# A change to a kernel

A Trainium2 kernel in raw Bass. Each change is traced through the code before it is run; then its result is given, and at the end why.

## The inputs

From the reference program:

~~~python
D_MODEL = 1024
BATCH = 1
SEQ = 1024
DEPTH = 1
DEC_BATCH = 8
DEC_SEQ = 16
PAST_LEN = 512
CHUNK = 64
N_META = 16
HEAD_DIM = 64
FOX_HEADS = 8
SWA_HEADS = 8
SWA_KV_HEADS = 2
WINDOW = 128
WINDOW_CHUNKS = WINDOW // CHUNK
SWA_BUF = min(WINDOW, PAST_LEN)
D_FF = 4 * D_MODEL
ROPE_THETA = 10000.0
Q_BLOCK = 128
EPS = 1e-6
FORGET_BIAS_INIT = 3.0
FOX_W = FOX_HEADS * HEAD_DIM
SWA_QW = SWA_HEADS * HEAD_DIM
SWA_KVW = SWA_KV_HEADS * HEAD_DIM
IN_SIZES = (FOX_W, FOX_W, FOX_W, FOX_HEADS, SWA_QW, SWA_KVW, SWA_KVW, D_MODEL, D_MODEL)
D_IN = sum(IN_SIZES)
kernel_name = "fox_swa_sink_meta_streaming_encoder_step"
_drawn_inputs = setup_inputs
def setup_inputs(seed: int = 0) -> dict:
    key = jax.random.key(seed)
    ks = jax.random.split(key, 20)
    nrm = lambda k, shape, scale: jax.random.normal(k, shape, jnp.float32) * scale
    return {
        'x_prompt': nrm(ks[0], (BATCH, SEQ, D_MODEL), 1.0),
        'x_sample': nrm(ks[1], (DEC_BATCH, DEC_SEQ, D_MODEL), 1.0),
        'cache_fox_k': nrm(ks[2], (DEPTH, DEC_BATCH, PAST_LEN, FOX_HEADS, HEAD_DIM), 1.0),
        'cache_fox_v': nrm(ks[3], (DEPTH, DEC_BATCH, PAST_LEN, FOX_HEADS, HEAD_DIM), 1.0),
        'cache_fox_logf': jax.nn.log_sigmoid(FORGET_BIAS_INIT + nrm(ks[4], (DEPTH, DEC_BATCH, PAST_LEN, FOX_HEADS), 1.0)),
        'cache_swa_k': nrm(ks[5], (DEPTH, DEC_BATCH, SWA_BUF, SWA_KV_HEADS, HEAD_DIM), 1.0),
        'cache_swa_v': nrm(ks[6], (DEPTH, DEC_BATCH, SWA_BUF, SWA_KV_HEADS, HEAD_DIM), 1.0),
        'meta_tokens': nrm(ks[7], (N_META, D_MODEL), 1.0),
        'w_in': nrm(ks[8], (DEPTH, D_MODEL, D_IN), D_MODEL ** -0.5),
        'b_forget': FORGET_BIAS_INIT + nrm(ks[9], (DEPTH, FOX_HEADS), 0.1),
        'attn_sinks': nrm(ks[10], (DEPTH, SWA_HEADS), 0.5),
        'w_o_fox': nrm(ks[11], (DEPTH, FOX_W, D_MODEL), FOX_W ** -0.5),
        'w_o_swa': nrm(ks[12], (DEPTH, SWA_QW, D_MODEL), SWA_QW ** -0.5),
        'w_out': nrm(ks[13], (DEPTH, D_MODEL, D_MODEL), D_MODEL ** -0.5),
        'g_pre_mix': 1.0 + nrm(ks[14], (DEPTH, D_MODEL), 0.05),
        'g_post_mix': 1.0 + nrm(ks[15], (DEPTH, D_MODEL), 0.05),
        'g_pre_mlp': 1.0 + nrm(ks[16], (DEPTH, D_MODEL), 0.05),
        'g_post_mlp': 1.0 + nrm(ks[17], (DEPTH, D_MODEL), 0.05),
        'w_up': nrm(ks[18], (DEPTH, D_MODEL, D_FF), D_MODEL ** -0.5),
        'w_down': nrm(ks[19], (DEPTH, D_FF, D_MODEL), D_FF ** -0.5),
    }
def setup_inputs(seed=0):
    import zlib
    import numpy as np
    out = dict(_drawn_inputs(seed))
    spreads = {}
    factors = {'attn_sinks': 8.0}
    for name, (base, spread) in spreads.items():
        noise = np.random.default_rng([zlib.crc32(name.encode()), seed]).standard_normal(out[name].shape)
        drawn = base * np.exp(spread * noise) if base else spread * noise
        out[name] = __import__('jax').numpy.asarray(drawn.astype(out[name].dtype))
    for name, factor in factors.items():
        out[name] = (out[name] * factor).astype(out[name].dtype)
    return out
~~~

## The kernel

This version passes the check below. Parts that the changes do not touch are left out, as marked.

~~~python
from contextlib import ExitStack
import concourse.bass as bass
from concourse import mybir
P = 128
F32 = mybir.dt.float32
F32R = mybir.dt.float32r
ALU = mybir.AluOpType
ACT = mybir.ActivationFunctionType
AX_X = mybir.AxisListType.X
D = 1024
KT = D // P
META, SEQ, STREAMS, NEW = 16, 1024, 8, 16
# ... lines 13 to 15 left out
TOK = SEQ + SAMPLE
NT = META + TOK
KEYS = META + SEQ
S0 = KEYS
HEADS, DH = 8, 64
FOX_W = HEADS * DH
DFF = 4 * D
EPS = 1e-6
SCALE = DH ** -0.5
BIG = 1e30
COL_QA, COL_KA, COL_VA, COL_F = 0, FOX_W, 2 * FOX_W, 3 * FOX_W
# ... lines 27 to 30 left out
CHUNK_ALL = [(0, 400), (400, 784), (784, 1168)]
CHUNK_TOK = [(META + 384 * c, META + 384 * c + 384) for c in range(3)]
TT = TOK // P
# ... lines 34 to 39 left out
U_F = 0
# ... lines 41 to 43 left out
ITEMS = 64
# ... lines 45 to 83 left out
NORM_R = 20
TURN, V_ROUND, K_ROUND, HI = {}, {}, {}, {}
def number_rounds():
    r, hi = NORM_R, 0
# ... lines 88 to 111 left out
class Unit:
    def __init__(self, b, per=0, it=0):
        self.n = b + per * it if per else b
        self.slot = b % 2
        self.nth = b // 2 + (per // 2) * it if per else b // 2
def layer(nc, I, O, scratch):
    o_scr, sig_scr, h_scr = scratch
    keep = ExitStack()
    with keep:
        def sb(name, shape, dt=F32, ctx=keep):
            return ctx.enter_context(nc.sbuf_tensor(name, shape, dt))
        def sem(name):
            return keep.enter_context(nc.semaphore(name))
        gb = [keep.enter_context(nc.psum_tensor(f"gb{c}", [P, 512], F32)) for c in range(3)]
        sc = [keep.enter_context(nc.psum_tensor(f"sc{c}", [P, 512], F32)) for c in range(2)]
        tp = [keep.enter_context(nc.psum_tensor(f"tp{c}", [P, 512], F32)) for c in range(2)]
        po = keep.enter_context(nc.psum_tensor("po", [P, 512], F32))
        dn = [sc[0], sc[1], tp[0], tp[1]]
        hb = [po, gb[2]]
        raw = [sb(f"raw{s}", [P, 1024]) for s in range(2)]
        wh = [sb(f"wh{s}", [P, 1024], F32R) for s in range(2)]
        wl = [sb(f"wl{s}", [P, 1024], F32R) for s in range(2)]
        ident = sb("ident", [P, P])
        ident_r = sb("ident_r", [P, P], F32R)
# ... lines 136 to 139 left out
        small = sb("small", [P, 160])
        mx, nm, ssum, rinv = small[:, 0:12], small[:, 12:16], small[:, 16:20], small[:, 20:24]
        bf = small[0:8, 34:35]
        sinkb, sinkrow, nsink = small[:, 36:44], small[:, 44:45], small[:, 24:32]
        ssq, var, rv, rstd = small[:, 48:60], small[:, 60:72], small[:, 72:84], small[:, 84:96]
# ... lines 145 to 151 left out
        xt = [sb(f"xt{t}", [P, D], ctx=A1) for t in range(10)]
        gpre = sb("gpre", [P, D], ctx=A1)
# ... lines 154 to 174 left out
        lz, le, lw_, ll, ld = (sb(f"lf{c}", [8, NT], ctx=A0) for c in range(5))
        lone, cum_lf = sb("lone", [8, KEYS], ctx=A0), sb("cum_lf", [8, KEYS], ctx=A0)
# ... lines 177 to 181 left out
        PTl = sb("PTl", [P, 18 * P], F32R, A2)
# ... lines 183 to 246 left out
        yacc = sb("yacc", [P, TT * D], ctx=B3)
# ... lines 248 to 250 left out
        Mk.close()
        E1 = ExitStack()
        hend = sb("hend", [P, TT * D], ctx=E1)
# ... lines 254 to 259 stand in the diff
        Ml3 = Ml[:, :].rearrange("p (k n) -> p k n", k=KT)
        Oh3 = Oh[:, :].rearrange("p (k n) -> p k n", k=KT)
        Ol3 = Ol[:, :].rearrange("p (k n) -> p k n", k=KT)
        raw_full = [sem(f"raw_full{s}") for s in range(2)]
        w_hi, w_lo, w_part, w_half = sem("w_hi"), sem("w_lo"), sem("w_part"), sem("w_half")
        gemm_done = sem("gemm_done")
        bank_free = [sem(f"bank_free{c}") for c in range(3)]
        tp_full = sem("tp_full")
        tp_free = [sem(f"tp_free{s}") for s in range(2)]
        tp_hi = sem("tp_hi")
        sc_full, sc_free = sem("sc_full"), sem("sc_free")
# ... lines 271 to 276 stand in the diff
        zero_s, one_set, tail_zero = sem("zero_s"), sem("one_set"), sem("tail_zero")
        q_kept, k_kept, v_kept = sem("q_kept"), sem("k_kept"), sem("v_kept")
        q_zero, vm_zero, meta_lo = sem("q_zero"), sem("vm_zero"), sem("meta_lo")
# ... lines 280 to 304 left out
        def cols_of(w, c0, reg=None, step=0):
            v = w.rearrange("(k p) n -> p k n", p=P)
            cs_ = bass.ds(reg * step + c0, P) if step else slice(c0, c0 + P)
            return [(lambda d: d[:, 0:4, :], v[:, 0:4, cs_]), (lambda d: d[:, 4:8, :], v[:, 4:8, cs_])]
# ... lines 309 to 314 left out
        def load(sp, U, parts):
            if not isinstance(U.n, int) or U.n >= 2:
                sp.wait_ge(w_lo, U.n - 1)
            dst = raw[U.slot][:, :].rearrange("p (k n) -> p k n", k=KT)
            for part, src in parts:
                sp.dma_start(part(dst), src).then_inc(raw_full[U.slot], 16)
        def hi(act, U, used=None):
            act.wait_ge(raw_full[U.slot], U.nth * 32 + 32)
            if not isinstance(U.n, int) or U.n >= 2:
                act.wait_ge(gemm_done, U.n * 3 - 3 if used is None else used)
            nc.scalar.activation(wh[U.slot][:, :], raw[U.slot][:, :], ACT.Copy).then_inc(w_hi, 1)
        def hi_half(act, U, x):
            if x == 0:
                act.wait_ge(raw_full[U.slot], U.nth * 32 + 32)
                act.wait_ge(gemm_done, U.n * 3 - 3)
            nc.scalar.activation(wh[U.slot][:, 512 * x:512 * x + 512], raw[U.slot][:, 512 * x:512 * x + 512],
                                 ACT.Copy).then_inc((w_half, w_hi)[x], 1)
        def lo(pool, U):
            pool.wait_ge(w_hi, U.n + 1)
            for x in range(4):
                q = slice(256 * x, 256 * x + 256)
                nc.gpsimd.tensor_tensor(wl[U.slot][:, q], raw[U.slot][:, q], wh[U.slot][:, q].bitcast(F32),
                                        ALU.subtract).then_inc(w_lo if x == 3 else w_part, 1)
        def gemm(pe, U, c, cols, between=()):
            if c == 0:
                pe.wait_ge(w_lo, U.n + 1)
            if not isinstance(U.n, int) or U.n > 0:
                pe.wait_ge(bank_free[c], U.n)
            a, b = cols
            for k in range(KT):
                ws = slice(k * P, (k + 1) * P)
                for j, (w_, x_) in enumerate(((wh, Xh3), (wl, Xh3), (wh, Xl3))):
                    last = nc.tensor.matmul(gb[c][:, 0:b - a], w_[U.slot][:, ws], x_[:, k, a:b],
                                            start=(k == 0 and j == 0), stop=(k == KT - 1 and j == 2))
                if k % 2 and k // 2 < len(between) and k < KT - 1:
                    between[k // 2]()
            last.then_inc(gemm_done, 1)
            for f in between[KT // 2 - 1:]:
                f()
        def apart(eng):
            eng.wait_ge(cst_in, 16)
# ... lines 356 to 362 stand in the diff
        XCOL = [0] + [META + P * t for t in range(9)]
# ... lines 364 to 388 stand in the diff
                if t:
# ... lines 390 to 417 stand in the diff
            y, t1, t2, w = rstd[:, a:b], nt1[:, a:b], nt2[:, a:b], var[:, a:b]
            nc.vector.tensor_tensor(t1, y, y, ALU.mult).then_inc(x_chain, 1)
            v.wait_ge(x_chain, base + 1)
            nc.vector.tensor_tensor(t2, t1, w, ALU.mult).then_inc(x_chain, 1)
            v.wait_ge(x_chain, base + 2)
            nc.vector.tensor_scalar(t1, t2, -0.5, 1.5, ALU.mult, ALU.add).then_inc(x_chain, 1)
            v.wait_ge(x_chain, base + 3)
# ... lines 425 to 456 stand in the diff
            pe.wait_ge(id_in, 16)
            def turn(t):
# ... lines 459 to 476 stand in the diff
                self.n = b + per * it if per else b
                self.half = b // 2 + (per // 2) * it if per else b // 2
        def later(base, d):
            return Count(base[0] + d, base[1], base[2])
        def positive(x):
            return not isinstance(x, int) or x > 0
        def round_fill(pe, R, blocks, n=P, m=P):
            if positive(R.half):
                pe.wait_ge(tp_free[R.slot], R.half)
            for j, src in enumerate(blocks):
                last = nc.tensor.transpose(four(tp[R.slot])[0:n, j, 0:m], src, ident[0:m, 0:m])
            last.then_inc(tp_full, 1)
        def round_read(eng, R):
            eng.wait_ge(tp_free[R.slot], R.half + 1)
        def rounds_read(eng, Rs):
            last = [(R.slot, at(eng, R.half + 1)) for R in list({R.slot: R for R in Rs}.values())]
            apart(eng)
            for slot, n in last:
                eng.wait_ge(tp_free[slot], n)
        def chunk_slot(pe, C):
            if positive(C.n) and not (isinstance(C.n, int) and C.n < 2):
                pe.wait_ge(sc_free, C.n - 1)
            return sc[C.slot]
        def part(t, reg, size, c0=0):
            if isinstance(reg, int):
                return t[:, c0 + reg * size:c0 + reg * size + size]
            return t[:, bass.ds(reg * size + c0, size)]
        def ahead(U):
# ... lines 505 to 539 stand in the diff
            sp.dma_start(cum_rows[0:HEADS, 0:KEYS], cum_lf[:, :]).then_inc(cum_out, 16)
        def ckb_load(sp, H):
            if H >= 2:
                sp.wait_ge(sc_free, FOX_CH[8 * H - 8])
            sp.wait_ge(cum_out, 16)
            sp.dma_start(ckb[H % 2][:, :], cum_rows[H:H + 1, 0:KEYS].to_broadcast([P, KEYS])).then_inc(ckb_in[H % 2], 16)
        def parts_of(m):
            w = I["w_in"]
            if m == U_KB:
                return cols_of(w, COL_KB)
            if m == U_VB:
                return cols_of(w, COL_VB)
# ... lines 552 to 565 left out
        def fill_pe(pe, fill, units, s, a, b):
            first = sum(fill[:s])
            for n in range(first + a, first + b):
# ... lines 569 to 571 left out
                if c == 0 and k == 0:
                    pe.wait_ge(w_lo, m + 1)
                if k == 0:
                    pe.wait_ge(bank_free[c], m)
                ws = slice(k * P, (k + 1) * P)
                nc.tensor.matmul(gb[c][:, 0:x1 - x0], wh[U.slot][:, ws], Xh3[:, k, x0:x1], start=(k == 0), stop=False)
                nc.tensor.matmul(gb[c][:, 0:x1 - x0], wl[U.slot][:, ws], Xh3[:, k, x0:x1], start=False, stop=False)
                last = nc.tensor.matmul(gb[c][:, 0:x1 - x0], wh[U.slot][:, ws], Xl3[:, k, x0:x1],
                                        start=False, stop=(k == KT - 1))
                if k == KT - 1:
                    last.then_inc(gemm_done, 1)
        def unit_kept(eng, m):
            for c in range(3):
                eng.wait_ge(bank_free[c], m + 1)
        def q_keep(act, m, c, p):
            a, b = CHUNK_ALL[c]
            if c == 0 and p >= 2:
# ... lines 589 to 594 stand in the diff
            a, b = CHUNK_ALL[c]
            if c == 0 and p >= 1:
                v.wait_ge(k_kept, p)
                v.wait_ge(k_hi, 2 * p)
                v.wait_ge(tp_full, K_ROUND[p - 1][-1] + 1)
            gemm_wait(v, Unit(m), c)
            nc.vector.tensor_copy(nB[:, a:b], gb[c][:, 0:b - a]).then_inc(bank_free[c], 1)
        def v_keep(v, m, c, p):
            a, b = CHUNK_ALL[c]
# ... lines 604 to 606 left out
            gemm_wait(v, Unit(m), c)
            nc.vector.tensor_copy(nC[:, a:b], gb[c][:, 0:b - a]).then_inc(bank_free[c], 1)
        def vb_keep(v, c):
# ... lines 610 to 613 left out
            gemm_wait(v, Unit(U_VB), c)
            nc.vector.tensor_copy(nA[1][:, a:b], gb[c][:, 0:b - a]).then_inc(bank_free[c], 1)
        def gate_act(act, U, c, g):
            if c == 0 and positive(g):
                act.wait_ge(sig_out, g * 16)
            gemm_wait(act, U, c)
            nc.scalar.activation(sig[:, 384 * c:384 * c + 384], gb[c][:, 0:384], ACT.Tanh,
                                 scale=0.5).then_inc(bank_free[c], 1)
        def gate_store(sp, U, g):
            n = at(sp, U.n + 1)
            apart(sp)
            for c in range(3):
                sp.wait_ge(bank_free[c], n)
# ... lines 627 to 629 left out
        def rope_act(act, U, c, m, scale):
            a, b = CHUNK_ALL[c]
            gemm_wait(act, U, c)
            if positive(m):
                act.wait_ge(rope_b, m)
            for h in range(4):
                o = h ^ 1
                nc.scalar.activation(sh[32 * h:32 * h + 32, 0:b - a], gb[c][32 * o:32 * o + 32, 0:b - a],
                                     ACT.Copy, scale=scale).then_inc(rope_sh, 1)
        sh0 = u[1][:, 512:912]
        def rope_copy_act(act, U, c, m, scale):
            a, b = CHUNK_ALL[c]
            gemm_wait(act, U, c)
            if m > 6:
                act.wait_ge(rope_mv, 64 * (m - 6))
            nc.scalar.activation(sh0[:, 0:b - a], gb[c][:, 0:b - a], ACT.Copy, scale=scale).then_inc(rope_sh, 1)
# ... lines 646 to 667 left out
        def q_split_act(act, M, y):
            p, h, c0 = M // 4, M % 4 // 2, META + 512 * (M % 2)
# ... lines 670 to 676 left out
        def q_split_dve(v, M):
            p, h, c0 = M // 4, M % 4 // 2, META + 512 * (M % 2)
# ... lines 679 to 703 left out
        def fox_scores_pe(pe, n, between=None):
# ... lines 705 to 844 left out
        def fox_pe(pe):
            for s in range(STEPS):
# ... lines 847 to 850 left out
                at_ = 0
                turns = len(TURN[n]) if 0 <= n < ITEMS else 0
                for j in range(min(turns, 2)):
                    fox_turn_pe(pe, n, j)
                if s % 8 == 7 and s < ITEMS:
                    at_ = 2
                if s < ITEMS:
                    fox_scores_pe(pe, s, lambda: fill_pe(pe, FOX_FILL, FOX_FILL_UNITS, s, 0, 2))
                if turns == 3:
                    m = min(at_ + 1, fill)
                    fill_pe(pe, FOX_FILL, FOX_FILL_UNITS, s, at_, m)
                    at_ = m
                    fox_turn_pe(pe, n, 2)
                if p < 4 and t in (2, 3):
                    for r in ((0, 1) if t == 2 else (2,)):
                        m = min(at_ + 2, fill)
                        fill_pe(pe, FOX_FILL, FOX_FILL_UNITS, s, at_, m)
                        at_ = m
# ... lines 869 to 1101 left out
        def qb_split_act(act, M, y):
            u_, c0, h = M // 4, META + 2 * P * (M % 4), y // 2
# ... lines 1104 to 1110 left out
        def qb_split_dve(v, M, h):
            u_, c0 = M // 4, META + 2 * P * (M % 4)
# ... lines 1113 to 1585 left out
        def sg_load(sp, s, f, reg=None):
# ... lines 1587 to 1626 left out
        def mix_pe(pe, M, y, c):
# ... lines 1628 to 1631 left out
            for k in range(4):
                ws = slice((4 * y + k) * P, (4 * y + k + 1) * P)
# ... lines 1634 to 1665 left out
        def mix_tile_dve(v, M, between=None):
# ... lines 1667 to 1720 left out
        def out_hi(act, k):
# ... lines 1722 to 1731 left out
            nc.scalar.activation(out_hl(k, True)[0], out_raw(k)[:, :], ACT.Copy).then_inc(wo_hi, 1)
        def out_lo(eng, tt, k):
            if k == 0:
                eng.wait_ge(w_hi, U_OUT + 1)
                tt(out_hl(k, True)[1], out_raw(k)[:, :], out_hl(k, True)[0].bitcast(F32), ALU.subtract).then_inc(w_lo, 1)
                return
            eng.wait_ge(wo_hi, k)
            tt(out_hl(k, True)[1], out_raw(k)[:, :], out_hl(k, True)[0].bitcast(F32), ALU.subtract).then_inc(wo_lo[k % 2], 1)
        def out_move_act(act):
            act.wait_ge(w_lo, U_OUT + 1)
            nc.scalar.activation(out_hl(0, False)[0], out_hl(0, True)[0], ACT.Copy).then_inc(wo_moved, 1)
        def out_move_dve(v):
            nc.vector.tensor_copy(out_hl(0, False)[1], out_hl(0, True)[1]).then_inc(wo_moved, 1)
        def out_pe(pe, tiles):
# ... lines 1746 to 1750 left out
            for k in range(KT):
                if 0 in tiles:
                    if k == 0:
                        pe.wait_ge(w_lo, U_OUT + 1)
# ... lines 1755 to 1760 left out
                for t in tiles:
                    ts = slice(P * t, P * t + P)
# ... lines 1763 to 1770 left out
        def out_turn(pe, t):
            pe.wait_ge(hn_done, t + 1)
            for h in range(2):
                if t:
                    pe.wait_ge(hT_free[h], t)
                for j in range(4):
                    last = nc.tensor.transpose(four(hb[h])[:, j, :], xr[t % 2][:, P * (4 * h + j):P * (4 * h + j) + P], ident[:, :])
                last.then_inc(hT_full, 1)
        stat = small[:, 48:160]
        class Link:
            def __init__(self, at):
                self.at = at
            def do(self, v, ins):
# ... lines 1784 to 1790 stand in the diff
            link.do(v, nc.vector.tensor_scalar(w, ss, 1.0 / D, EPS, ALU.mult, ALU.add))
            nc.vector.reciprocal(r, w).then_inc(rv_done, 1)
        def norm_newton(v, y, w, t1):
            link.do(v, nc.vector.tensor_tensor(t1, y, y, ALU.mult))
            link.do(v, nc.vector.tensor_tensor(t1, t1, w, ALU.mult))
            link.do(v, nc.vector.tensor_scalar(t1, t1, -0.5, 1.5, ALU.mult, ALU.add))
            link.do(v, nc.vector.tensor_tensor(y, y, t1, ALU.mult))
        def st(c, t, n=1):
            return stat[:, 16 * (t % 2) + c:16 * (t % 2) + c + n]
        def out_act_a(act, t):
# ... lines 1801 to 1811 left out
            nc.scalar.activation(st(4, t), st(3, t), ACT.Sqrt).then_inc(sq_done, 1)
        def out_act_b(act, t):
# ... lines 1814 to 1817 left out
            nc.scalar.activation(st(11, t), st(10, t), ACT.Sqrt).then_inc(sq_done, 1)
        def stored(eng):
            eng.wait_ge(h_out[0], 16 * (TT // 2 + 1))
            eng.wait_ge(h_out[1], 16 * (TT // 2))
        def out_dve_a(v, t):
            if t == 0:
                for h in range(2):
                    v.wait_ge(dn_full, h + 1)
# ... lines 1826 to 1832 stand in the diff
            for h in range(2):
                hs = slice(512 * h, 512 * h + 512)
                if t == 0:
                    v.wait_ge(dn_kept, 2)
                    nc.vector.scalar_tensor_tensor(tb[0][:, hs], tb[0][:, hs], st(4, t), gpost[:, hs],
                                                   ALU.mult, ALU.mult).then_inc(dn_free, 1)
                    continue
                nc.vector.scalar_tensor_tensor(tb[t % 2][:, hs], dn[(2 * t + h) % 4][:, :], st(4, t), gpost[:, hs],
                                               ALU.mult, ALU.mult).then_inc(dn_free, 1)
        def out_pool(pool, t):
            pool.wait_ge(dn_free, 2 * t + 2)
            pool.wait_ge(xr_in[t % 2], 16 * (t // 2 + 1))
            nc.gpsimd.tensor_tensor(tb[t % 2][:, :], tb[t % 2][:, :], xr[t % 2][:, :], ALU.add).then_inc(h_done, 1)
# ... lines 1846 to 1852 stand in the diff
        UP_B = U_MIX + 16
        DB = 2 * TT
        WB = U_OUT + 1
        def mlp_unit(g, j, down):
            return Unit(U_MLP + 2 * j + down, 2 * GRP, g)
        def mlp_sp_early(sp, j):
            if j == 0:
                sp.wait_ge(wo_lo[1], 3)
            else:
                sp.wait_ge(w_lo, WB + 1)
            U = mlp_unit(0, j, 0)
            dst = raw[U.slot][:, :].rearrange("p (k n) -> p k n", k=KT)
            for part_, src in cols_of(I["w_up"], P * j):
                sp.dma_start(part_(dst), src).then_inc(raw_full[U.slot], 16)
        def mlp_sp(sp, g):
            first = isinstance(g, int) and g == 0
            order = ((2, 0), (0, 1), (1, 1), (3, 0), (2, 1), (3, 1)) if first else [(j, d) for j in range(GRP) for d in (0, 1)]
            for j, down in order:
# ... lines 1871 to 1875 left out
                    else:
                        sp.wait_ge(w_lo, g * GRP + (WB + j))
# ... lines 1878 to 1881 left out
                    for part_, src in parts:
                        sp.dma_start(part_(dst), src).then_inc(raw_full[U.slot], 16)
# ... lines 1884 to 1895 left out
        def mlp_hi(act, g, j, down):
            U = mlp_unit(g, j, down)
            act.wait_ge(raw_full[U.slot], U.nth * 32 + 32)
            if down:
                act.wait_ge(dn_full, g * 18 + DB)
                act.wait_ge(hT_full, 2 * TT)
                if isinstance(g, int) and g == 0:
                    stored(act)
                nc.scalar.activation(dh[:, D * j:D * j + D], raw[U.slot][:, :], ACT.Copy).then_inc(d_hi, 1)
# ... lines 1905 to 1917 left out
        def mlp_up_pe(pe, g, j, c):
# ... lines 1919 to 1925 left out
            for k in range(KT):
                ws = slice(P * k, P * k + P)
# ... lines 1928 to 1940 left out
        def mlp_up_dve(v, g, j, c):
# ... lines 1942 to 1948 left out
            nc.vector.tensor_tensor(Ul[:, us], rl2, Uh[:, us].bitcast(F32), ALU.subtract).then_inc(u_lo, 1)
# ... lines 1950 to 1966 left out
        def mlp_down_dve(v, g, t, h):
# ... lines 1968 to 1977 left out
            nc.vector.tensor_tensor(ys, dn[q % 3][:, :], ys, ALU.add).then_inc(dn_free, 1)
        def end_sp(sp):
            sp.wait_ge(gemm_done, OUT_G + 12 * NGRP)
            stored(sp)
            sp.dma_start(gend[:, :], I["g_post_mlp"].to_broadcast([P, D])).then_inc(g3_in, 16)
            for t in range(TT):
                sp.dma_start(hend[:, D * t:D * t + D], h_scr[P * t:P * t + P, :]).then_inc(x_in[t], 16)
# ... lines 1985 to 1987 left out
            sp.wait_ge(y_out, 16 * TT)
        def end_act(act, t):
            if t == 0:
                act.wait_ge(gemm_done, OUT_G + 12 * NGRP)
            else:
                act.wait_ge(sq_b, TT + t)
# ... lines 1994 to 1996 left out
            act.wait_ge(rv_done, 2 * TT + t + 1)
            nc.scalar.activation(stat[:, 62 + t:63 + t], stat[:, 52 + t:53 + t], ACT.Sqrt).then_inc(sq_done, 1)
        def end_dve(v, t):
# ... lines 2000 to 2006 stand in the diff
            nc.vector.scalar_tensor_tensor(yt, yt, one(62), gend[:, :], ALU.mult, ALU.mult).then_inc(yn_done, 1)
            if t % 2:
                v.wait_ge(yn_done, t + 1)
                v.wait_ge(x_in[t], 48 if t < 8 else 32)
                nc.vector.tensor_tensor(yt, yt, ht, ALU.add).then_inc(y_done[1], 1)
        def end_pool(pool):
            for t in range(0, TT, 2):
                yt, ht = yacc[:, D * t:D * t + D], hend[:, D * t:D * t + D]
                pool.wait_ge(yn_done, t + 1)
                pool.wait_ge(x_in[t], 48 if t < 8 else 32)
                nc.gpsimd.tensor_tensor(yt, yt, ht, ALU.add).then_inc(y_done[0], 1)
        block = keep.enter_context(nc.Block())
        def attention_done(eng):
            eng.wait_ge(kb_out, 16 * 7)
            for x in range(2):
                eng.wait_ge(o_out[x], 16 * 8)
            eng.wait_ge(qb_kept, 8)
        @block.sync
        def _(sp):
# ... lines 2026 to 2044 left out
            with sp.Fori(0, 3) as it:
                for s in range(2):
                    M = Mix(it, s)
                    load(sp, ahead(M.U), mix_parts(2 + s, it))
# ... lines 2049 to 2051 left out
            mlp_sp(sp, 0)
            with sp.Fori(1, NGRP) as g:
                mlp_sp(sp, g)
            end_sp(sp)
# ... lines 2056 to 2066 stand in the diff
                hi(act, Unit(n))
                if n == 4:
                    k_split_act(act, 0)
            fox_act(act)
# ... lines 2071 to 2076 left out
            hi(act, ahead(Sam(3, 1).U))
# ... lines 2078 to 2095 left out
            nc.scalar.activation(small[:, 156:157], ident[:, 0:1], ACT.Sqrt).then_inc(root_table, 1)
# ... lines 2097 to 2123 left out
                        mlp_hi(act, g, j + 1, 1)
            groups(act, group)
            for t in range(TT):
                end_act(act, t)
# ... lines 2128 to 2140 stand in the diff
            fox_dve(v)
            pre_dve(v)
            swa_dve(v)
            attention_done(v)
# ... lines 2145 to 2186 left out
            def group(g):
# ... lines 2188 to 2191 left out
                for t in range(TT):
                    for h in range(2):
                        mlp_down_dve(v, g, t, h)
                    if isinstance(g, int) and g > 0 and t:
                        end_dve(v, t - 1)
            groups(v, group)
# ... lines 2198 to 2206 stand in the diff
            fox_keep_pool(pool, 0, 2, k_kept, kTs, nB, 1.0)
            fox_keep_pool(pool, 0, 3, v_kept, vTs, nC, 1.0)
            fox_pool(pool)
            pre_pool(pool)
# ... lines 2211 to 2222 left out
            for h in range(HEADS):
                nc.gpsimd.tensor_copy(nselr[64:80, NEW * h:NEW * h + NEW], ident[64:80, 64:80]).then_inc(zero_s, 1)
# ... lines 2225 to 2248 left out
            def group(g):
                if not isinstance(g, int) or g > 0:
# ... lines 2251 to 2256 left out
                    if j + 1 < GRP:
                        mlp_lo(pool, g, j + 1, 1)
            groups(pool, group)
            end_pool(pool)
# ... lines 2261 to 2267 stand in the diff
            fox_pe(pe)
            pre_pe(pe)
            pe.sem_inc(sam_free, 2)
            swa_pe(pe)
            streams(pe, sam_first_pe, sam_rest_pe)
            for n, (y, c) in enumerate(FIRST_MIX):
# ... lines 2274 to 2330 left out
def kernel(**inputs):
# ... lines 2332 to 2335 left out
    arrays, I = {}, {}
    for name, a in [(n, inputs[n]) for n in _INS] + list(tables().items()):
        a = np.ascontiguousarray(a)
        arrays[f"in_{name}"] = a
        I[name] = nc.dram_tensor(f"in_{name}", a.shape, F32, kind="ExternalInput").ap()
    for name in ("w_in", "w_o_fox", "w_o_swa", "w_out", "w_up", "w_down"):
        I[name] = I[name].rearrange("o k n -> (o k) n")
# ... lines 2343 to 2352 left out
~~~

## The check

Each version is built for the chip and then run in the instruction-level simulator with its race detector on. The run must end, and the outputs must be finite and agree with the reference within bounds. A version can fail by a data race, a semaphore race, a deadlock, NaN or inf, wrong values, a read of memory that it has not written, or a refusal by the build. The simulator fills memory that was never written with NaN and refuses most reads of bytes that still belong to an earlier tile.

## Change 1, to the kernel above

~~~diff
--- before.py
+++ after.py
@@ -254,6 +254,9 @@
         gend = sb("gend", [P, D], ctx=E1)
         jend = sb("jend", [P, D], ctx=E1)
         E1.close()
+        fw = PTl[:, 8 * P:16 * P]
+        fw3 = fw.rearrange("p (k n) -> p k n", k=KT)
+        fbank = [po, gb[2], po]
         Xh3 = Xh[:, :].rearrange("p (k n) -> p k n", k=KT)
         Xl3 = Xl[:, :].rearrange("p (k n) -> p k n", k=KT)
         Mh3 = Mh[:, :].rearrange("p (k n) -> p k n", k=KT)
@@ -271,6 +274,7 @@
         cst_in, cst_r, id_in, gpre_in = sem("cst_in"), sem("cst_r"), sem("id_in"), sem("gpre_in")
         x_in = [sem(f"x_in{t}") for t in range(10)]
         g_in, ssq_done, rstd_done, x_chain = sem("g_in"), sem("ssq_done"), sem("rstd_done"), sem("x_chain")
+        bf_in, lf_low, f_zero = sem("bf_in"), sem("lf_low"), sem("f_zero")
         sq_done, xs_done, x_hi, x_lo = sem("sq_done"), sem("xs_done"), sem("x_hi"), sem("x_lo")
         lf_chain, lf_act, lf_done, cum_out = sem("lf_chain"), sem("lf_act"), sem("lf_done"), sem("cum_out")
         ckb_in = [sem(f"ckb_in{h}") for h in range(2)]
@@ -356,7 +360,7 @@
         def at(eng, x):
             return x if isinstance(x, int) else eng.snap(eng.to_reg(x))
         def gemm_wait(eng, U, c):
-            eng.wait_ge(gemm_done, U.n * 3 + (c + 1))
+            eng.wait_ge(gemm_done, first_done(U.n, c) if isinstance(U.n, int) and U.n < 2 else U.n * 3 + (c + 1))
         def four(bank):
             return bank[:, :].rearrange("p (j n) -> p j n", j=4)
         XROWS = [META] + [P] * 9
@@ -364,25 +368,28 @@
         XSRC = [I["meta_tokens"]] + [I["x_prompt"][0, P * t:P * t + P, :] for t in range(8)] + [
             I["x_sample"].rearrange("b l d -> (b l) d")]
         def norm_sp(sp):
+            def rows_in(*ts):
+                for t in ts:
+                    sp.dma_start(xt[t][0:XROWS[t], :], XSRC[t]).then_inc(x_in[t], 16)
             sp.dma_start(ident[:, :], I["cst"][:, C_ID:C_ID + P]).then_inc(id_in, 16)
-            for t in range(10):
-                sp.dma_start(xt[t][0:XROWS[t], :], XSRC[t]).then_inc(x_in[t], 16)
-                if t == FIRST - 1:
-                    sp.dma_start(gpre[:, :], I["g_pre_mix"].to_broadcast([P, D])).then_inc(gpre_in, 16)
-                    load(sp, Unit(0), cols_of(I["w_in"], COL_F))
+            rows_in(0, 1)
+            sp.dma_start(gpre[:, :], I["g_pre_mix"].to_broadcast([P, D])).then_inc(gpre_in, 16)
+            rows_in(2, 3)
+            load(sp, Unit(U_F), cols_of(I["w_in"], COL_F))
+            rows_in(4)
             load(sp, Unit(1), cols_of(I["w_in"], COL_QA))
+            rows_in(5, 6, 7, 8, 9)
+            sp.wait_ge(x_chain, 1)
+            sp.dma_start(bf, I["b_forget"].rearrange("o h -> h o")).then_inc(bf_in, 16)
             sp.dma_start(cst[:, 0:MB], I["cst"][:, C_BAND:C_BAND + MB]).then_inc(cst_in, 16)
             sp.dma_start(cst[:, MB + META:T_NSEL], I["cst"][:, C_BAND + MB:C_SEL]).then_inc(cst_in, 16)
             sp.dma_start(nC[:, 0:P], I["cst"][:, C_MASK:C_MASK + P]).then_inc(cst_in, 16)
             for a in (0, 32):
                 sp.dma_start(cst[a:a + 32, T_NSEL:T_ALL], I["cst"][0:32, C_NSEL:C_NSEL + P]).then_inc(cst_in, 16)
-            sp.wait_ge(x_chain, 1)
             sp.dma_start(sinkb, I["attn_sinks"].to_broadcast([P, HEADS])).then_inc(g_in, 16)
-            sp.dma_start(bf, I["b_forget"].rearrange("o h -> h o")).then_inc(g_in, 16)
             for h in range(HEADS):
                 row = (h % 4) * 32 + (h // 4) * 16
                 sp.dma_start(sinkrow[row:row + 16, :], I["attn_sinks"][:, h:h + 1].to_broadcast([16, 1])).then_inc(g_in, 16)
-        FIRST = 4
         def norm_act(act):
             def square(t):
                 act.wait_ge(x_in[t], 16)
@@ -390,28 +397,62 @@
                     act.wait_ge(ssq_done, t)
                 nc.scalar.activation(junk[0:XROWS[t], :], xt[t][0:XROWS[t], :], ACT.Square,
                                      accum_out=ssq[0:XROWS[t], t:t + 1]).then_inc(ssq_done, 1)
-            def root(a, b):
-                act.wait_ge(rstd_done, 1 if a == 0 else 2)
-                nc.scalar.activation(rstd[:, a:b], rv[:, a:b], ACT.Sqrt).then_inc(sq_done, 1)
-            act.wait_ge(x_chain, 1)
-            for t in range(FIRST):
-                square(t)
-            root(0, FIRST)
-            between = {0: (4, 5), 1: (6, 7), 2: (8,), 3: (9,)}
-            for t in range(10):
-                for later_ in between.get(t, ()):
-                    square(later_)
+            def root(i):
+                act.wait_ge(rstd_done, i + 1)
+                nc.scalar.activation(rstd[:, 2 * i:2 * i + 2], rv[:, 2 * i:2 * i + 2], ACT.Sqrt).then_inc(sq_done, 1)
+            def high(t):
                 n, c0 = XROWS[t], XCOL[t]
                 for h in range(2):
                     act.wait_ge(tp_full, 2 * t + h + 1)
-                    nc.scalar.activation(Xh3[:, 4 * h:4 * h + 4, c0:c0 + n], four(tp[h])[:, :, 0:n],
+                    nc.scalar.activation(Xh3[:, 4 * h:4 * h + 4, c0:c0 + n], four(x_bank(t, h))[:, :, 0:n],
                                          ACT.Copy).then_inc(x_hi, 1)
-                if t == 1:
-                    hi(act, Unit(0))
-                if t == 3:
-                    root(FIRST, 10)
-                if t == 5:
-                    hi(act, Unit(1))
+            act.wait_ge(x_chain, 1)
+            nc.scalar.activation(small[:, 33:34], small[:, 33:34], ACT.Sqrt)
+            square(0)
+            square(1)
+            root(0)
+            square(2)
+            square(3)
+            root(1)
+            high(0)
+            f_hi_act(act)
+            high(1)
+            square(4)
+            high(2)
+            hi(act, Unit(1))
+            high(3)
+            square(5)
+            root(2)
+            square(6)
+            square(7)
+            root(3)
+            high(4)
+            square(8)
+            high(5)
+            square(9)
+            root(4)
+            high(6)
+            f_low_act(act, 0)
+            high(7)
+            high(8)
+            f_low_act(act, 1)
+            high(9)
+        def f_hi_act(act):
+            act.wait_ge(raw_full[0], 32)
+            act.wait_ge(f_zero, 1)
+            nc.scalar.activation(fw3[:, :, 0:8], raw[0][:, :].rearrange("p (k n) -> p k n", k=KT)[:, :, 0:8],
+                                 ACT.Copy).then_inc(w_hi, 1)
+        def f_lo_pool(pool):
+            pool.wait_ge(w_hi, 1)
+            nc.gpsimd.tensor_tensor(fw3[:, :, 32:40], raw[0][:, :].rearrange("p (k n) -> p k n", k=KT)[:, :, 0:8],
+                                    fw3[:, :, 0:8].bitcast(F32), ALU.subtract).then_inc(w_lo, 1)
+        def hi_second(act):
+            act.wait_ge(raw_full[0], 64)
+            nc.scalar.activation(wh[0][:, :], raw[0][:, :], ACT.Copy).then_inc(w_hi, 1)
+        def first_done(n, c):
+            return 2 * c + n + 1
+        def x_bank(t, h):
+            return (sc if t % 2 else tp)[h]
         def rsqrt_dve(v, n, base, y0_ready, y0_count):
             a, b = n
             v.wait_ge(y0_ready, y0_count)
@@ -425,32 +466,63 @@
             nc.vector.tensor_tensor(y, y, t1, ALU.mult).then_inc(x_chain, 1)
             v.wait_ge(x_chain, base + 4)
         def norm_dve(v):
-            nc.vector.memset(small[:, :], 1.0).then_inc(x_chain, 1)
-            v.wait_ge(id_in, 16)
-            nc.vector.tensor_copy(ident_r[:, :], ident[:, :]).then_inc(cst_r, 1)
-            for t in range(11):
-                if t in (0, FIRST):
-                    a, b, at_ = (0, FIRST, 1) if t == 0 else (FIRST, 10, 6)
-                    v.wait_ge(ssq_done, b)
-                    nc.vector.tensor_scalar(var[:, a:b], ssq[:, a:b], 1.0 / D, EPS, ALU.mult, ALU.add).then_inc(x_chain, 1)
-                    v.wait_ge(x_chain, at_ + 1)
-                    nc.vector.reciprocal(rv[:, a:b], var[:, a:b]).then_inc(rstd_done, 1)
-                    rsqrt_dve(v, (a, b), at_ + 1, sq_done, 1 if t == 0 else 2)
-                    v.wait_ge(gpre_in, 16)
-                if t < 10:
+            def inverse(i):
+                a, b, at_ = 2 * i, 2 * i + 2, 1 + 5 * i
+                v.wait_ge(ssq_done, b)
+                nc.vector.tensor_scalar(var[:, a:b], ssq[:, a:b], 1.0 / D, EPS, ALU.mult, ALU.add).then_inc(x_chain, 1)
+                v.wait_ge(x_chain, at_ + 1)
+                nc.vector.reciprocal(rv[:, a:b], var[:, a:b]).then_inc(rstd_done, 1)
+            def newton(i):
+                rsqrt_dve(v, (2 * i, 2 * i + 2), 2 + 5 * i, sq_done, i + 1)
+            def scaled(*ts):
+                for t in ts:
                     n = XROWS[t]
                     nc.vector.scalar_tensor_tensor(xt[t][0:n, :], xt[t][0:n, :], rstd[0:n, t:t + 1], gpre[0:n, :],
                                                    ALU.mult, ALU.mult).then_inc(xs_done, 1)
-                if t >= 1:
-                    s, n, c0 = t - 1, XROWS[t - 1], XCOL[t - 1]
-                    for h in range(2):
-                        v.wait_ge(x_hi, 2 * s + h + 1)
-                        nc.vector.tensor_tensor(Xl3[:, 4 * h:4 * h + 4, c0:c0 + n], four(tp[h])[:, :, 0:n],
-                                                Xh3[:, 4 * h:4 * h + 4, c0:c0 + n].bitcast(F32),
-                                                ALU.subtract).then_inc(tp_free[h], 1)
+            def low(s):
+                n, c0 = XROWS[s], XCOL[s]
+                for h in range(2):
+                    v.wait_ge(x_hi, 2 * s + h + 1)
+                    nc.vector.tensor_tensor(Xl3[:, 4 * h:4 * h + 4, c0:c0 + n], four(x_bank(s, h))[:, :, 0:n],
+                                            Xh3[:, 4 * h:4 * h + 4, c0:c0 + n].bitcast(F32),
+                                            ALU.subtract).then_inc(tp_free[h], 1)
+            nc.vector.memset(small[:, :], 1.0).then_inc(x_chain, 1)
+            nc.vector.memset(fw.bitcast(F32), 0.0).then_inc(f_zero, 1)
+            v.wait_ge(id_in, 16)
+            nc.vector.tensor_copy(ident_r[:, :], ident[:, :]).then_inc(cst_r, 1)
+            inverse(0)
+            newton(0)
+            v.wait_ge(gpre_in, 16)
+            scaled(0, 1)
+            inverse(1)
+            low(0)
+            newton(1)
+            scaled(2, 3)
+            low(1)
+            low(2)
+            low(3)
+            inverse(2)
+            newton(2)
+            scaled(4, 5)
+            inverse(3)
+            newton(3)
+            low(4)
+            scaled(6)
+            low(5)
+            scaled(7)
+            inverse(4)
+            low(6)
+            newton(4)
+            scaled(8)
+            low(7)
+            lf_dve_z(v, 0)
+            scaled(9)
+            low(8)
+            low(9)
+            lf_dve_z(v, 1)
             v.wait_ge(cst_in, 80)
             nc.vector.tensor_scalar(mask_r[:, :], nC[:, 0:P], -1.0, None, ALU.mult).then_inc(cst_r, 1)
-            v.wait_ge(g_in, 16 * 10)
+            v.wait_ge(g_in, 16 * 9)
             nc.vector.tensor_scalar(nsink, sinkb, -1.0, None, ALU.mult).then_inc(cst_r, 1)
             nc.vector.memset(cst[:, MB:MB + META], BIG).then_inc(cst_r, 1)
         def norm_pe(pe):
@@ -459,18 +531,48 @@
                 n = XROWS[t]
                 pe.wait_ge(xs_done, t + 1)
                 for h in range(2):
-                    if t:
-                        pe.wait_ge(tp_free[h], t)
+                    if t >= 2:
+                        pe.wait_ge(tp_free[h], t - 1)
                     for j in range(4):
                         k = 4 * h + j
-                        last = nc.tensor.transpose(four(tp[h])[:, j, 0:n], xt[t][0:n, k * P:(k + 1) * P], ident[0:n, 0:n])
+                        last = nc.tensor.transpose(four(x_bank(t, h))[:, j, 0:n], xt[t][0:n, k * P:(k + 1) * P],
+                                                   ident[0:n, 0:n])
                     last.then_inc(tp_full, 1)
+            def gates(c, between=()):
+                a, b = CHUNK_ALL[c]
+                if c == 0:
+                    pe.wait_ge(w_lo, 1)
+                if c == 2:
+                    pe.wait_ge(bank_free[0], 1)
+                for k in range(KT):
+                    for j, x_ in enumerate((Xh3, Xl3)):
+                        last = nc.tensor.matmul(fbank[c][:, 0:b - a], fw3[:, k, :], x_[:, k, a:b],
+                                                start=(k == 0 and j == 0), stop=(k == KT - 1 and j == 1))
+                    if k % 2 and k // 2 < len(between):
+                        between[k // 2]()
+                last.then_inc(gemm_done, 1)
+            def first(c, between=()):
+                a, b = CHUNK_ALL[c]
+                if c == 0:
+                    pe.wait_ge(w_lo, 2)
+                if c == 2:
+                    pe.wait_ge(bank_free[1], 1)
+                for k in range(KT):
+                    ws = slice(k * P, (k + 1) * P)
+                    for j, (w_, x_) in enumerate(((wh, Xh3), (wl, Xh3), (wh, Xl3))):
+                        last = nc.tensor.matmul(gb[c][:, 0:b - a], w_[1][:, ws], x_[:, k, a:b],
+                                                start=(k == 0 and j == 0), stop=(k == KT - 1 and j == 2))
+                    if k % 2 and k // 2 < len(between):
+                        between[k // 2]()
+                last.then_inc(gemm_done, 1)
             for t in range(4):
                 turn(t)
+            turns = (((), (4, 5, 6)), ((7,), (8, 9)), ((), ()))
             for c in range(3):
                 for h in range(2):
                     pe.wait_ge(tp_free[h], 3 * c + 4)
-                gemm(pe, Unit(0), c, CHUNK_ALL[c], [lambda t=t: turn(t) for t in range(3 * c + 4, 3 * c + 7) if t < 10])
+                gates(c, [lambda t=t: turn(t) for t in turns[c][0]])
+                first(c, [lambda t=t: turn(t) for t in turns[c][1]])
         class Count:
             def __init__(self, b, per=0, it=0):
                 self.slot = b % 2
@@ -505,35 +607,46 @@
             V = Unit(0)
             V.n, V.slot, V.nth = U.n + 2, U.slot, U.nth + 1
             return V
+        def f_low_act(act, c):
+            a, b = CHUNK_ALL[c]
+            act.wait_ge(gemm_done, first_done(0, c))
+            nc.scalar.activation(le[:, a:b], fbank[c][32:40, 0:b - a], ACT.Copy).then_inc(lf_low, 1)
         def lf_dve_z(v, c):
             a, b = CHUNK_ALL[c]
-            gemm_wait(v, Unit(U_F), c)
-            nc.vector.tensor_scalar(lz[:, a:b], gb[c][0:8, 0:b - a], bf, None, ALU.add).then_inc(bank_free[c], 1)
+            if c == 0:
+                v.wait_ge(bf_in, 16)
+            v.wait_ge(lf_low, c + 1)
+            nc.vector.scalar_tensor_tensor(lz[:, a:b], fbank[c][0:8, 0:b - a], bf, le[:, a:b],
+                                           ALU.add, ALU.add).then_inc(bank_free[c], 1)
         def lf_dve(v):
             for c in range(3):
                 v.wait_ge(bank_free[c], 1)
             nc.vector.scalar_tensor_tensor(le[:, :], lz[:, :], -1.0, lz[:, :], ALU.mult, ALU.min).then_inc(lf_chain, 1)
+            nc.vector.memset(lone[:, :], 1.0).then_inc(lf_chain, 1)
             v.wait_ge(lf_act, 1)
             nc.vector.tensor_scalar(lw_[:, :], le[:, :], 1.0, None, ALU.add).then_inc(lf_chain, 1)
-            v.wait_ge(lf_chain, 2)
+            v.wait_ge(lf_chain, 3)
             nc.vector.scalar_tensor_tensor(ld[:, :], lw_[:, :], -1.0, le[:, :], ALU.add, ALU.subtract).then_inc(lf_chain, 1)
             v.wait_ge(lf_act, 2)
-            v.wait_ge(lf_chain, 3)
-            nc.vector.reciprocal(le[:, :], lw_[:, :]).then_inc(lf_chain, 1)
             v.wait_ge(lf_chain, 4)
+            nc.vector.scalar_tensor_tensor(lz[:, :], lz[:, :], 0.0, ll[:, :], ALU.min, ALU.subtract).then_inc(lf_chain, 1)
+            v.wait_ge(lf_act, 3)
             nc.vector.tensor_tensor(ld[:, :], ld[:, :], le[:, :], ALU.mult).then_inc(lf_chain, 1)
-            nc.vector.scalar_tensor_tensor(lz[:, :], lz[:, :], 0.0, ll[:, :], ALU.min, ALU.subtract).then_inc(lf_chain, 1)
             v.wait_ge(lf_chain, 6)
             nc.vector.tensor_tensor(lfq[:, :], lz[:, :], ld[:, :], ALU.add).then_inc(lf_chain, 1)
-            nc.vector.memset(lone[:, :], 1.0).then_inc(lf_chain, 1)
-            v.wait_ge(lf_chain, 8)
+            v.wait_ge(lf_chain, 7)
             nc.vector.tensor_tensor_scan(cum_lf[:, :], lone[:, :], lfq[:, 0:KEYS], 0.0,
                                          ALU.mult, ALU.add).then_inc(lf_done, 1)
         def lf_act_(act):
             act.wait_ge(lf_chain, 1)
             nc.scalar.activation(le[:, :], le[:, :], ACT.Exp).then_inc(lf_act, 1)
-            act.wait_ge(lf_chain, 2)
+            q_keep(act, 1, 2, 0)
+            act.wait_ge(lf_chain, 3)
             nc.scalar.activation(ll[:, :], lw_[:, :], ACT.Ln).then_inc(lf_act, 1)
+            hi(act, Unit(3))
+            act.wait_ge(lf_chain, 4)
+            act.wait_ge(lf_act, 2)
+            nc.scalar.activation(le[:, :], ll[:, :], ACT.Exp, scale=-1.0).then_inc(lf_act, 1)
         cum_rows = h_scr.rearrange("(x two) d -> x (two d)", two=2)
         def cum_store(sp):
             sp.wait_ge(lf_done, 1)
@@ -589,6 +702,8 @@
                 act.wait_ge(q_kept, p - 1)
                 act.wait_ge(q_hi, 8 * (p - 1))
                 act.wait_ge(q_lo, 4 * (p - 1))
+            if m == 1:
+                act.wait_ge(bank_free[c], 1)
             gemm_wait(act, Unit(m), c)
             nc.scalar.activation(nA[p % 2][:, a:b], gb[c][:, 0:b - a], ACT.Copy, scale=-SCALE).then_inc(bank_free[c], 1)
         def k_keep(v, m, c, p):
@@ -1784,7 +1899,7 @@
                 ins.then_inc(x_chain, 1)
                 self.at += 1
                 v.wait_ge(x_chain, self.at)
-        link = Link(11)
+        link = Link(26)
         def norm_var(v, ss, w, r, add=None):
             if add is not None:
                 link.do(v, nc.vector.tensor_tensor(ss, ss, add, ALU.add))
@@ -1826,7 +1941,7 @@
                     nc.vector.tensor_copy(tb[0][:, 512 * h:512 * h + 512], dn[h][:, :]).then_inc(dn_kept, 1)
             v.wait_ge(sq_a, 2 * t + 2)
             norm_var(v, st(0, t), st(2, t), st(3, t), st(1, t))
-            v.wait_ge(sq_done, 2 * t + 3)
+            v.wait_ge(sq_done, 2 * t + 6)
             norm_newton(v, st(4, t), st(2, t), st(5, t))
             if t >= 2:
                 v.wait_ge(h_out[t % 2], 16 * (t // 2))
@@ -1846,7 +1961,7 @@
         def out_dve_b(v, t):
             v.wait_ge(sq_b, t + 1)
             norm_var(v, st(8, t), st(9, t), st(10, t))
-            v.wait_ge(sq_done, 2 * t + 4)
+            v.wait_ge(sq_done, 2 * t + 7)
             norm_newton(v, st(11, t), st(9, t), st(12, t))
             nc.vector.scalar_tensor_tensor(xr[t % 2][:, :], tb[t % 2][:, :], st(11, t), gmlp[:, :],
                                            ALU.mult, ALU.mult).then_inc(hn_done, 1)
@@ -2000,7 +2115,7 @@
             one = lambda c: stat[:, c + t:c + t + 1]
             v.wait_ge(sq_b, TT + t + 1)
             norm_var(v, one(32), one(42), one(52))
-            v.wait_ge(sq_done, 2 * TT + 3 + t)
+            v.wait_ge(sq_done, 2 * TT + 6 + t)
             norm_newton(v, one(62), one(42), one(72))
             v.wait_ge(g3_in, 16)
             yt, ht = yacc[:, D * t:D * t + D], hend[:, D * t:D * t + D]
@@ -2056,11 +2171,11 @@
         @block.scalar
         def _(act):
             norm_act(act)
-            hi(act, Unit(2))
+            hi_second(act)
+            for c in range(2):
+                q_keep(act, 1, c, 0)
+            f_low_act(act, 2)
             lf_act_(act)
-            for c in range(3):
-                q_keep(act, 1, c, 0)
-            hi(act, Unit(3))
             for y in range(2):
                 q_split_act(act, 0, y)
             for n in (4, 5):
@@ -2128,13 +2243,13 @@
         @block.vector
         def _(v):
             norm_dve(v)
-            for c in range(3):
-                lf_dve_z(v, c)
+            lf_dve_z(v, 2)
             lf_dve(v)
+            for c in range(2):
+                k_keep(v, 2, c, 0)
             q_split_dve(v, 0)
             q_zero_dve(v, 0, DH)
-            for c in range(3):
-                k_keep(v, 2, c, 0)
+            k_keep(v, 2, 2, 0)
             k_split_dve(v, 0)
             for c in range(3):
                 v_keep(v, 3, c, 0)
@@ -2198,9 +2313,8 @@
             end_dve(v, TT - 1)
         @block.gpsimd
         def _(pool):
-            for n in range(2):
-                lo(pool, Unit(n))
-            for n in range(2, 5):
+            f_lo_pool(pool)
+            for n in range(1, 5):
                 lo(pool, Unit(n))
             fox_keep_pool(pool, 0, 1, q_kept, qTs, nA[0], -1.0)
             lo(pool, Unit(5))
@@ -2261,7 +2375,7 @@
         @block.tensor
         def _(pe):
             norm_pe(pe)
-            for n in (1, 2, 3):
+            for n in (2, 3):
                 for c in range(3):
                     gemm(pe, Unit(n), c, CHUNK_ALL[c])
             pe.wait_ge(cst_r, 2)
~~~

### Trace

1. Inventory.
- Names: `fw` = `PTl[:, 8P:16P]`, `fw3`, `fbank = [po, gb[2], po]`; semaphores `bf_in`, `lf_low`, `f_zero`.
- `gemm_wait`: units 0 and 1 use `first_done`.
- `norm_sp`: DMA order changes; `bf` moves to `bf_in`.
- `norm_act`: five root groups, a Sqrt on `small[:, 33:34]`, `f_hi_act`, `f_low_act(0/1)`.
- `norm_dve`: `fw` memset, new order, `g_in` wait 16*9.
- `norm_pe`: tiles alternate `tp`/`sc`; `gates` and `first` replace `gemm(Unit(0))` and `gemm(Unit(1))`.
- `lf_dve_z`, `lf_dve`, `lf_act_`: new sums, reciprocal on ScalarE, new counts.
- `q_keep`: extra `bank_free` wait. `Link(26)`; `sq_done` waits +3.
- Engine blocks: `hi_second`, reordered `q_keep`/`k_keep`, `f_lo_pool`.

2. `x_chain`. The memset gives 1. `inverse(0)` gives 2 and waits `at_ + 1` = 2; `newton(0)` has base 2 and ends at 6. `inverse(1)`: `at_` = 6, count 7, newton to 11. `inverse(4)`: 22, newton to 26. `Link(26)` matches. `sq_done` ends the norm at 5 instead of 2, so 2t+3 becomes 2t+6, 2t+4 becomes 2t+7 and the end becomes 2*TT+6+t. All three agree.

3. `gemm_done`. The PE order is gates0, first0, gates1, first1, gates2, first2, giving 1 to 6. `2 * c + n + 1` gives (0,0)=1, (1,0)=2, (0,1)=3, (1,2)=6. Unit 2 chunk 0 is then 7 = 2*3+1. `hi(act, Unit(3))` waits 6, after the last read of `wh[1]`.

4. Weight counts. `w_hi`: `f_hi_act` 1, `hi(Unit(1))` 2, `hi_second` 3, `hi(Unit(3))` 4. `w_lo`: `f_lo_pool` 1, `lo(Unit(1))` 2, `lo(Unit(2))` 3. Could the second load of `raw[0]` overtake its readers? `load` of Unit 2 waits `w_lo` 1, which follows Pool's read; Pool waited `w_hi` 1, which follows ScalarE's. `hi_second` drops the `gemm_done` wait, but `wh[0]` has no earlier reader because `gates` uses `fw3`. The same holds for `wl[0]`.

5. `fw` bytes. The DVE memset increments `f_zero`; `f_hi_act` waits for it and writes columns 0:8 of each k block; Pool, after `w_hi` 1, writes 32:40; PE waits `w_lo` 1. So all 128 stationary columns are written. Output rows 0:8 hold high weight times (Xh+Xl), rows 32:40 low weight times (Xh+Xl). Their sum plus `bf` is z. What else shares the bytes of `PTl` is in lines left out, as is the first PTl write.

6. PSUM transposes. Tile t uses `tp` for even and `sc` for odd t. `turn(t)` waits `tp_free[h]` at t-1, so `low(t-2)` on the same bank is complete: t=2 waits 1, t=9 waits 8. Could a score chunk later overwrite `sc` while `low(9)` reads it, since `chunk_slot` skips waits for C.n < 2? `pe.wait_ge(tp_free[h], 3 * c + 4)` with c=2 waits 10, so PE has already seen `low(9)`. `tp_full` still ends at 20 = `NORM_R` and `tp_free` at 10 per slot.

7. `po` and `gb[2]`. gates0 writes `po`; `f_low_act(0)` reads rows 32:40, then `lf_dve_z(0)` after `lf_low` 1 reads rows 0:8, so the two readers never meet in one bank. gates2 waits `bank_free[0]` 1. gates1 writes `gb[2]`; first2 waits `bank_free[1]` 1. Is `po` from gates2 safe afterwards? Unit 2 chunk 2 waits `bank_free[2]` 2, and that second count is from `q_keep(1,2)`, which waited for count 1 from `lf_dve_z(2)`. The added `q_keep` wait also keeps each `bank_free` count to one possible incrementer.

8. Deadlock, first part. ACT `root(0)` needs `inverse(0)` (squares 0,1). `root(1)` needs `inverse(1)`, after `scaled(0,1)`. DVE `low(0)` needs `high(0)`, directly after `root(1)`. `high(2)` needs turn 2: `xs_done` 3 and `tp_free` 1, both reached after `high(0)`. `low(3)` needs `high(3)`, which follows `hi(Unit(1))`. `inverse(2)` needs square 5, after `high(3)`. `root(3)` needs `inverse(3)`, after `scaled(4,5)` and `newton(2)` (root 2, earlier). These are all forward edges.

9. Deadlock, second part. PE `gates(0)` needs `tp_free` 4 and `w_lo` 1; `first(0)` needs `w_lo` 2, from `hi(Unit(1))`, and carries turns 4,5,6 at k=1,3,5. Turn 6 needs `low(4)` and `scaled(6)`; `low(4)` needs `high(4)`, before square 8. `root(4)` needs `inverse(4)`, after `low(5)`, which needs `high(5)`; square 9 precedes the root. `low(6)` needs `high(6)`, after `root(4)`. `gates(1)` waits 7 = lows 0..6, matching columns up to 784. Turn 7 needs `scaled(7)`. `lf_dve_z(0)` needs `f_low_act(0)`, `gemm_done` 1. Turn 8 needs 7 lows and `scaled(8)`; turn 9 needs `low(7)` and `scaled(9)`. `f_low_act(1)` needs gates1 (3). `gates(2)` needs 10 lows and `lf_dve_z(0)`. No cycle.

10. Forget gate. DVE counts: le 1, lone 2, lw 3, ld 4, lz 5, ld 6, lfq 7. ACT Exp waits 1; Ln waits 3; the inverse `exp(-ll)` waits 4, so both DVE readers of `le` are done, and waits `lf_act` 2 for `ll`. DVE multiplies after `lf_act` 3. Value: min(z,0) - ln w + ((w-1)-e)/w, the same formula as before. `lfq` waits 6 and the scan waits 7. `lf_dve` overwrites `le` after `lf_low` 3 was met in `lf_dve_z(2)`. Another waiter on `lf_chain` 8 would be stuck; none is printed.

11. `hi(act, Unit(3))` now stands inside `lf_act_`, before `lf_act` 3 and so before `lf_done`. If SP ran `cum_store` before loading Unit 3, this would close a cycle. The SP lines are left out; the printed `load` only needs `w_lo` 2.

12. Early scratch writes. `le` is now written while tiles 7 to 9 are unfinished, and `lz` while tiles 8 and 9 are. They live in A0 and `xt` in A1; the relation of those regions is not printed. When `f_low_act(0)` writes, ACT has seen `tp_full` 14, so tiles 0..6 have been transposed; a shared base would put `lz` and `le` (4672 bytes each) over `xt[0]` to `xt[2]`. `q_keep(1,0)` follows `high(9)`, so every tile has been read by PE.

13. Operands. `lf_dve_z` has one PSUM input, `le` and `bf` at partition 0. The VectorE page in the Trainium skill allows a [P,1] scalar, and the PSUM page limits VectorE to one PSUM tensor; both hold. ScalarE shifts 32:40 to 0:8, as `rope_act` shifts by quadrants. `bf` is loaded after `x_chain` 1 and guarded by `bf_in` 16. `g_in` gets 1+8 = 9 DMAs, wait 144. Column 33 is written by the memset, before its Sqrt. `fw` is zeroed through a float32 view; whether the build wants rounded producers for F32R the Trainium skill does not say.

14. Block order. `k_keep(2,0)` and `(2,1)` need `gemm_done` 7 and 8; PE needs `bank_free[0]`, `[1]` at 2 and `w_lo` 3, all independent of `q_split`. `q_keep(1,2)` in `lf_act_` needs `lf_dve_z(2)`, issued before `lf_dve`. This holds.

15. Weighing. No printed line yields a fault. The riskiest access is gates2 rewriting `po`, closed by `pe.wait_ge(bank_free[0], 1)`. What remains is unseen: aliases of `fw` and the lf tiles, and the SP order. The forecast is a pass.

Verdict before the run: it passes the check (chance of passing: 75 in 100).

### Result

The version passed the check. It also gave the right result on a Trainium2 chip.

## Why change 1 passed

A near version failed with a semaphore race:

~~~text
SemaphoreRace: PE (I-8063) waits for semaphore $108 bank_free1 >= 1, which can be met by DVE (I-3772) (incremented it to 1) and also by Activation (I-940) (incremented it to 2): on hardware the wait may pass after either.
~~~

From that version to this one:

~~~diff
--- before.py
+++ after.py
@@ -703,4 +703,6 @@
                 act.wait_ge(q_hi, 8 * (p - 1))
                 act.wait_ge(q_lo, 4 * (p - 1))
+            if m == 1:
+                act.wait_ge(bank_free[c], 1)
             gemm_wait(act, Unit(m), c)
             nc.scalar.activation(nA[p % 2][:, a:b], gb[c][:, 0:b - a], ACT.Copy, scale=-SCALE).then_inc(bank_free[c], 1)
~~~

The weak place is the shared bank `fbank = [po, gb[2], po]`. `gates(1)` writes `gb[2]`, while `first(1)` writes `gb[1]` and waits on no `bank_free`. Both `lf_dve_z(v, 1)` and `q_keep(act, 1, 1, 0)` increment `bank_free[1]`. `first(2)`, which overwrites `gb[2]`, waits with `pe.wait_ge(bank_free[1], 1)`.

DVE issues `lf_dve_z(v, 1)` after `low(9)`. ScalarE reaches `q_keep` for chunk 1 on `gemm_done` 4, and nothing else there waits for that DVE add. Without the added line, ScalarE's increment could be first and release PE while DVE still had to read `gb[2]`.

The near version's message shows this: `bank_free1 >= 1` can be met by DVE or by Activation. The PE wait is likely the one in `first(2)`. The line `act.wait_ge(bank_free[c], 1)` under `if m == 1:` puts DVE's increment first; the rule comes from the message.

Chunks 0 and 2 had an order already. `scaled(9)` follows `lf_dve_z(v, 0)` and feeds turn 9, `high(9)` and then `q_keep`. Chunk 2's `q_keep` follows `act.wait_ge(lf_chain, 1)`, issued by DVE after `lf_dve_z(v, 2)`. In the old order, `gemm(Unit(1), 1)` itself waited `bank_free[1]` 1. This version also gave the right result on the chip; the near version on a chip is not run.

The trace in hindsight. The forecast was right. Step 7 decided it: it names the first2 wait on `bank_free[1]` and says the added `q_keep` wait leaves each count one incrementer, but never shows that only chunk 1 needed this. Step 15 is false in "The riskiest access is gates2 rewriting `po`, closed by `pe.wait_ge(bank_free[0], 1)`": before `gates(2)` PE waits `tp_free` 10, and `low(9)` follows `lf_dve_z(v, 0)` on DVE. The riskiest access is `first(2)` rewriting `gb[2]`. The counts 26, 6 and 7 recompute correctly. Steps 5, 11, 12 and the float32 view in 13 rested on left-out lines or an open rule; the pass settles them for this version.

To carry over. When a change interleaves two units' matmuls and lets them share a bank and its free count, check for each chunk that the second increment is ordered after the first, or after the wait that counts only the first; its own matmul's completion is enough only if that matmul is itself so ordered.
